# Layer-1 differential softmax normalised after the value product, and output-projection chunks re-spread over the last attention steps

A Trainium2 kernel in raw Bass, reviewed for correctness before it was run.

## The reference

~~~python
import math
import jax, jax.numpy as jnp
from jax import lax
import numpy as np
D_MODEL = 1024
BATCH = 1
SEQ = 256
DEPTH = 2
N_MIXERS = 2
HEAD_DIM = 64
MEM_LEN = 256
MEM_HEADS = 4
MIX_HEADS = D_MODEL // HEAD_DIM - MEM_HEADS
SWA_Q_HEADS = MIX_HEADS
SWA_KV_HEADS = MIX_HEADS // 4
WINDOW = 128
BLOCK = 128
DIFF_HEADS = MIX_HEADS // 2
DIFF_V_DIM = 2 * HEAD_DIM
N_EXPERTS = 64
TOP_K = 8
N_GROUPS = 8
TOPK_GROUPS = 4
EXPERT_HIDDEN = D_MODEL // 4
SHARED_HIDDEN = D_MODEL // 4
ROUTED_SCALE = 2.5
MOE_BLOCK = 256
DN_ALPHA = (2.0 * DEPTH) ** 0.25
DN_BETA = (8.0 * DEPTH) ** -0.25
LN_EPS = 1e-5
NEG = -1e30
kernel_name = 'hybrid_swa_sink_diffattn_memxattn_moe_deepnorm'
def alibi_slopes(n):
    def pow2_slopes(m):
        start = 2.0 ** (-8.0 / m)
        return [start ** (i + 1) for i in range(m)]
    if (n & (n - 1)) == 0:
        s = pow2_slopes(n)
    else:
        c = 2 ** int(math.floor(math.log2(n)))
        s = pow2_slopes(c) + pow2_slopes(2 * c)[0::2][: n - c]
    return jnp.asarray(np.array(s, dtype=np.float32))
def layer_norm(x, g, b):
    xf = x.astype(jnp.float32)
    mu = jnp.mean(xf, axis=-1, keepdims=True)
    var = jnp.mean(jnp.square(xf - mu), axis=-1, keepdims=True)
    y = (xf - mu) * lax.rsqrt(var + LN_EPS) * g.astype(jnp.float32) + b.astype(jnp.float32)
    return y.astype(x.dtype)
def rms_norm(x, g):
    xf = x.astype(jnp.float32)
    y = xf * lax.rsqrt(jnp.mean(jnp.square(xf), axis=-1, keepdims=True) + LN_EPS)
    return (y * g.astype(jnp.float32)).astype(x.dtype)
def swa_sink_attention(q, k, v, sinks, slopes):
    B, S = q.shape[:2]
    nb = S // BLOCK
    g = SWA_Q_HEADS // SWA_KV_HEADS
    qb = q.reshape(B, nb, BLOCK, SWA_KV_HEADS, g, HEAD_DIM)
    kb = k.reshape(B, nb, BLOCK, SWA_KV_HEADS, HEAD_DIM)
    vb = v.reshape(B, nb, BLOCK, SWA_KV_HEADS, HEAD_DIM)
    shift = lambda t: jnp.concatenate([jnp.zeros_like(t[:, :1]), t[:, :-1]], axis=1)
    kk = jnp.concatenate([shift(kb), kb], axis=2)
    vv = jnp.concatenate([shift(vb), vb], axis=2)
    qi = jnp.arange(BLOCK)[:, None]
    kj = jnp.arange(2 * BLOCK)[None, :]
    dist = qi - kj + BLOCK
    kpos = (jnp.arange(nb)[:, None] - 1) * BLOCK + jnp.arange(2 * BLOCK)[None, :]
    valid = ((dist >= 0) & (dist < WINDOW))[None] & (kpos >= 0)[:, None, :]
    s = jnp.einsum('bnqhgd,bnkhd->bnhgqk', qb, kk).astype(jnp.float32) * (HEAD_DIM ** -0.5)
    s = s - slopes.reshape(SWA_KV_HEADS, g)[:, :, None, None] * dist.astype(jnp.float32)
    s = jnp.where(valid[None, :, None, None], s, NEG)
    sink = sinks.astype(jnp.float32).reshape(SWA_KV_HEADS, g)[None, None, :, :, None, None]
    m = jnp.maximum(jnp.max(s, axis=-1, keepdims=True), sink)
    p = jnp.exp(s - m)
    p = p / (jnp.sum(p, axis=-1, keepdims=True) + jnp.exp(sink - m))
    out = jnp.einsum('bnhgqk,bnkhd->bnqhgd', p.astype(v.dtype), vv)
    return out.reshape(B, S, SWA_Q_HEADS * HEAD_DIM)
def diff_attention(q, k, v, lam, slopes):
    B, S = q.shape[:2]
    nb = S // BLOCK
    qblocks = jnp.swapaxes(q.reshape(B, nb, BLOCK, DIFF_HEADS, 2, HEAD_DIM), 0, 1)
    kpos = jnp.arange(S)
    def one_block(args):
        qblk, n = args
        qpos = n * BLOCK + jnp.arange(BLOCK)
        dist = qpos[:, None] - kpos[None, :]
        s = jnp.einsum('bqhcd,bkhcd->bhcqk', qblk, k).astype(jnp.float32) * (HEAD_DIM ** -0.5)
        s = s - slopes[None, :, None, None, None] * dist.astype(jnp.float32)
        s = jnp.where(dist >= 0, s, NEG)
        p = jax.nn.softmax(s, axis=-1)
        a = p[:, :, 0] - lam * p[:, :, 1]
        return jnp.einsum('bhqk,bkhe->bqhe', a.astype(v.dtype), v)
    out = lax.map(one_block, (qblocks, jnp.arange(nb)))
    return jnp.swapaxes(out, 0, 1).reshape(B, S, DIFF_HEADS, DIFF_V_DIM)
def memory_attention(q, mem, w_kv):
    B, S = q.shape[:2]
    kv = mem @ w_kv
    km, vm = jnp.split(kv, 2, axis=-1)
    km = km.reshape(B, MEM_LEN, MEM_HEADS, HEAD_DIM)
    vm = vm.reshape(B, MEM_LEN, MEM_HEADS, HEAD_DIM)
    s = jnp.einsum('bshd,bmhd->bhsm', q, km).astype(jnp.float32) * (HEAD_DIM ** -0.5)
    p = jax.nn.softmax(s, axis=-1)
    out = jnp.einsum('bhsm,bmhd->bshd', p.astype(vm.dtype), vm)
    return out.reshape(B, S, MEM_HEADS * HEAD_DIM)
def moe_ffn(x, w_router, router_bias, w_gate, w_up, w_down, ws_gate, ws_up, ws_down):
    B, S, D = x.shape
    n = B * S
    xt = x.reshape(n, D)
    aff = jax.nn.sigmoid((xt @ w_router).astype(jnp.float32))
    sel = aff + router_bias.astype(jnp.float32)
    per_group = N_EXPERTS // N_GROUPS
    gscore = jnp.sum(lax.top_k(sel.reshape(n, N_GROUPS, per_group), 2)[0], axis=-1)
    gidx = lax.top_k(gscore, TOPK_GROUPS)[1]
    gmask = jnp.sum(jax.nn.one_hot(gidx, N_GROUPS, dtype=jnp.float32), axis=1) > 0
    emask = jnp.repeat(gmask, per_group, axis=1)
    eidx = lax.top_k(jnp.where(emask, sel, -jnp.inf), TOP_K)[1]
    gates = jnp.take_along_axis(aff, eidx, axis=-1)
    gates = gates / jnp.sum(gates, axis=-1, keepdims=True) * ROUTED_SCALE
    nk = n * TOP_K
    flat_e = eidx.reshape(-1)
    flat_t = jnp.repeat(jnp.arange(n, dtype=jnp.int32), TOP_K)
    flat_g = gates.reshape(-1)
    order = jnp.argsort(flat_e)
    se, st, sg = flat_e[order], flat_t[order], flat_g[order]
    counts = jnp.bincount(flat_e, length=N_EXPERTS)
    padded = (counts + MOE_BLOCK - 1) // MOE_BLOCK * MOE_BLOCK
    starts = jnp.cumsum(counts) - counts
    pends = jnp.cumsum(padded)
    pstarts = pends - padded
    dest = pstarts[se] + (jnp.arange(nk) - starts[se])
    n_rows = (nk + N_EXPERTS * (MOE_BLOCK - 1) + MOE_BLOCK - 1) // MOE_BLOCK * MOE_BLOCK
    n_blocks = n_rows // MOE_BLOCK
    row_t = jnp.full((n_rows,), n, jnp.int32).at[dest].set(st)
    row_g = jnp.zeros((n_rows,), jnp.float32).at[dest].set(sg)
    block_e = jnp.clip(jnp.searchsorted(pends, jnp.arange(n_blocks) * MOE_BLOCK, side='right'), 0, N_EXPERTS - 1)
    x_pad = jnp.concatenate([xt, jnp.zeros((1, D), xt.dtype)], axis=0)
    def expert_block(args):
        rows, e = args
        xb = x_pad[rows]
        h = jax.nn.silu(xb @ w_gate[e]) * (xb @ w_up[e])
        return h @ w_down[e]
    yb = lax.map(expert_block, (row_t.reshape(n_blocks, MOE_BLOCK), block_e)).reshape(n_rows, D)
    routed = jax.ops.segment_sum(yb * row_g[:, None].astype(yb.dtype), row_t, num_segments=n + 1)[:n]
    shared = (jax.nn.silu(xt @ ws_gate) * (xt @ ws_up)) @ ws_down
    return (routed + shared).reshape(B, S, D)
def setup_inputs(seed: int = 0) -> dict:
    key = jax.random.key(seed)
    ks = jax.random.split(key, 24)
    D = D_MODEL
    n_a = (DEPTH + 1) // 2
    n_b = DEPTH // 2
    sd = D ** -0.5
    nrm = lambda k, shape, scale: jax.random.normal(k, shape, jnp.float32) * scale
    qa, kva = SWA_Q_HEADS * HEAD_DIM, SWA_KV_HEADS * HEAD_DIM
    qb, vb = DIFF_HEADS * 2 * HEAD_DIM, DIFF_HEADS * DIFF_V_DIM
    mq = MEM_HEADS * HEAD_DIM
    w_in_a = jnp.concatenate([nrm(ks[0], (n_a, D, qa + kva), sd),
                              nrm(ks[1], (n_a, D, kva), sd * DN_BETA),
                              nrm(ks[2], (n_a, D, mq), sd)], axis=-1)
    w_in_b = jnp.concatenate([nrm(ks[3], (n_b, D, 2 * qb), sd),
                              nrm(ks[4], (n_b, D, vb), sd * DN_BETA),
                              nrm(ks[5], (n_b, D, mq), sd)], axis=-1)
    w_mem_kv = jnp.concatenate([nrm(ks[6], (DEPTH, D, mq), sd),
                                nrm(ks[7], (DEPTH, D, mq), sd * DN_BETA)], axis=-1)
    return {
        'x': nrm(ks[8], (BATCH, SEQ, D), 1.0),
        'mem': nrm(ks[9], (BATCH, MEM_LEN, D), 1.0),
        'w_in_a': w_in_a,
        'sinks': nrm(ks[10], (n_a, SWA_Q_HEADS), 0.5),
        'w_in_b': w_in_b,
        'lambda_qk': nrm(ks[11], (n_b, 4, HEAD_DIM), 0.1),
        'subln_g': 1.0 + nrm(ks[12], (n_b, DIFF_V_DIM), 0.02),
        'w_mem_kv': w_mem_kv,
        'w_out': nrm(ks[13], (DEPTH, D, D), sd * DN_BETA),
        'ln_g': 1.0 + nrm(ks[14], (DEPTH, 2, D), 0.02),
        'ln_b': nrm(ks[15], (DEPTH, 2, D), 0.02),
        'w_router': nrm(ks[16], (DEPTH, D, N_EXPERTS), sd),
        'router_bias': nrm(ks[17], (DEPTH, N_EXPERTS), 0.01),
        'w_gate': nrm(ks[18], (DEPTH, N_EXPERTS, D, EXPERT_HIDDEN), sd),
        'w_up': nrm(ks[19], (DEPTH, N_EXPERTS, D, EXPERT_HIDDEN), sd),
        'w_down': nrm(ks[20], (DEPTH, N_EXPERTS, EXPERT_HIDDEN, D), EXPERT_HIDDEN ** -0.5 * DN_BETA),
        'w_shared_gate': nrm(ks[21], (DEPTH, D, SHARED_HIDDEN), sd),
        'w_shared_up': nrm(ks[22], (DEPTH, D, SHARED_HIDDEN), sd),
        'w_shared_down': nrm(ks[23], (DEPTH, SHARED_HIDDEN, D), SHARED_HIDDEN ** -0.5 * DN_BETA),
    }
def reference(x, mem, w_in_a, sinks, w_in_b, lambda_qk, subln_g, w_mem_kv, w_out, ln_g, ln_b,
              w_router, router_bias, w_gate, w_up, w_down, w_shared_gate, w_shared_up, w_shared_down):
    B, S, D = x.shape
    slopes_a = alibi_slopes(SWA_Q_HEADS)
    slopes_b = alibi_slopes(DIFF_HEADS)
    qa, kva = SWA_Q_HEADS * HEAD_DIM, SWA_KV_HEADS * HEAD_DIM
    qb, vb = DIFF_HEADS * 2 * HEAD_DIM, DIFF_HEADS * DIFF_V_DIM
    for i in range(DEPTH):
        j = i // N_MIXERS
        if i % N_MIXERS == 0:
            h = x @ w_in_a[j]
            q, k, v, q_mem = jnp.split(h, [qa, qa + kva, qa + 2 * kva], axis=-1)
            mix = swa_sink_attention(q.reshape(B, S, SWA_Q_HEADS, HEAD_DIM),
                                     k.reshape(B, S, SWA_KV_HEADS, HEAD_DIM),
                                     v.reshape(B, S, SWA_KV_HEADS, HEAD_DIM),
                                     sinks[j], slopes_a)
        else:
            h = x @ w_in_b[j]
            q, k, v, q_mem = jnp.split(h, [qb, 2 * qb, 2 * qb + vb], axis=-1)
            lam_init = 0.8 - 0.6 * math.exp(-0.3 * i)
            lp = lambda_qk[j].astype(jnp.float32)
            lam = jnp.exp(jnp.sum(lp[0] * lp[1])) - jnp.exp(jnp.sum(lp[2] * lp[3])) + lam_init
            o = diff_attention(q.reshape(B, S, DIFF_HEADS, 2, HEAD_DIM),
                               k.reshape(B, S, DIFF_HEADS, 2, HEAD_DIM),
                               v.reshape(B, S, DIFF_HEADS, DIFF_V_DIM), lam, slopes_b)
            mix = (rms_norm(o, subln_g[j]) * (1.0 - lam_init)).reshape(B, S, vb)
        mem_out = memory_attention(q_mem.reshape(B, S, MEM_HEADS, HEAD_DIM), mem, w_mem_kv[i])
        y = jnp.concatenate([mix, mem_out], axis=-1) @ w_out[i]
        x = layer_norm(DN_ALPHA * x + y, ln_g[i, 0], ln_b[i, 0])
        f = moe_ffn(x, w_router[i], router_bias[i], w_gate[i], w_up[i], w_down[i],
                    w_shared_gate[i], w_shared_up[i], w_shared_down[i])
        x = layer_norm(DN_ALPHA * x + f, ln_g[i, 1], ln_b[i, 1])
    return x
_drawn_inputs = setup_inputs
def setup_inputs(seed=0):
    import zlib
    import numpy as np
    out = dict(_drawn_inputs(seed))
    spreads = {}
    factors = {'sinks': 2.99, 'subln_g': 3.894}
    for name, (base, spread) in spreads.items():
        noise = np.random.default_rng([zlib.crc32(name.encode()), seed]).standard_normal(out[name].shape)
        drawn = base * np.exp(spread * noise) if base else spread * noise
        out[name] = __import__('jax').numpy.asarray(drawn.astype(out[name].dtype))
    for name, factor in factors.items():
        out[name] = (out[name] * factor).astype(out[name].dtype)
    return out
~~~

## The kernel before

This version passed the check below.

Parts that the change does not touch are left out, as marked.

~~~python
import math
from contextlib import ExitStack
import numpy as np
import concourse.bass as bass
from concourse import mybir
F32 = mybir.dt.float32
BF16 = mybir.dt.bfloat16
F32R = mybir.dt.float32r
I32 = mybir.dt.int32
ALU = mybir.AluOpType
ACT = mybir.ActivationFunctionType
AX_X = mybir.AxisListType.X
P = 128
D = 1024
SEQ = 256
MEM = 256
HD = 64
DEPTH = 2
MEM_HEADS = 4
MIX_HEADS = D // HD - MEM_HEADS
KV_HEADS = MIX_HEADS // 4
DIFF_HEADS = MIX_HEADS // 2
NE = 64
NGROUP = 8
PER_GROUP = NE // NGROUP
TOPK_GROUPS = 4
HID = D // 4
ROUTED_SCALE = 2.5
ALPHA = (2.0 * DEPTH) ** 0.25
LN_EPS = 1e-5
SCALE = HD ** -0.5
WINDOW = 128
KV_COLS = 2 * KV_HEADS * HD
KT = D // P
TT = SEQ // P
FT = HID // P
SLOTS = 64
TILE_SLOTS = SLOTS // TT
NO_SLOT = 1.0e6
RING = 4
SLOT_F32 = 3 * KT * HID
PAIRS = NE // 2
UNROLL = RING // 2
STEPS = PAIRS // UNROLL
OCTET = 8
OCT_PAIRS = OCTET // 2
OCTETS = NE // OCTET
RES_PAIR = 16
RES_STEP = RES_PAIR // UNROLL
RES_OCTET = RES_PAIR // OCT_PAIRS
HEADS_EARLY, HEADS_LATE = slice(0, 10), slice(10, 12)
MASKED = -1.0e32
BIG = 1.0e30
NBUF = 4
BATCH = 4
# ... lines 56 to 65 left out
def build_trunk(nc, x_in, mem_in, w_in_a, sinks, w_in_b, lambda_qk, subln_g, w_mem_kv, w_out, ln_g, ln_b,
# ... lines 67 to 94 left out
    HEADS_BASE = len(products[1]) - TT * DIFF_HEADS
# ... lines 96 to 117 left out
    with ExitStack() as ctx:
        def sb(name, shape, dt=F32):
            return ctx.enter_context(nc.sbuf_tensor(name, shape, dt))
        named = {}
        def sem(name):
            if name not in named:
                named[name] = ctx.enter_context(nc.semaphore(name))
# ... lines 125 to 217 left out
        banks = [ctx.enter_context(nc.psum_tensor(f"bank{i}", [P, 512], F32)) for i in range(8)]
# ... lines 219 to 325 left out
        IDENT = 2
        CONSTS = 15
        ROWS = (2, 5)
        WARM = (8, 3, 7)
        @block.sync
        def _(sp):
# ... lines 332 to 419 left out
            for l in range(DEPTH):
# ... lines 421 to 448 left out
                for n, k in enumerate(first_experts[l]):
                    if n == 1:
                        sp.wait_ge(sem("softened"), sum(len(jobs[i]) for i in range(l + 1)))
                        sp.dma_start(shared_wd, by_row_pair(ws_down[l])).then_inc(sem(f"shared_wd_landed_{l}"), 16)
                    used(sp, last_in[l, (expert_slot0[l] + k) % RING])
# ... lines 454 to 545 left out
        def _(pool):
# ... lines 547 to 553 left out
            step(pool.memset(ident[:], 0.0))
            step(pool.affine_select(out=ident[:], in_=ident[:], compare_op=ALU.not_equal, fill=1.0, base=0,
                                    pattern=[[-1, P]], channel_multiplier=1))
            step(pool.tensor_copy(ident_bf[:], ident[:]))
            step(pool.memset(ones[:], 1.0))
            step(pool.affine_select(out=before[:], in_=ones[:], compare_op=ALU.is_gt, fill=0.0, base=0,
                                    pattern=[[1, P]], channel_multiplier=-1))
            def distances():
                step(pool.iota(negdist[:], pattern=[[1, 2 * P]], base=-P, channel_multiplier=-1,
                               allow_small_or_imprecise_dtypes=True))
            distances()
            step(pool.affine_select(out=negdist[:], in_=negdist[:], compare_op=ALU.is_ge, fill=MASKED, base=P,
                                    pattern=[[-1, 2 * P]], channel_multiplier=1))
            step(pool.affine_select(out=negdist[:], in_=negdist[:], compare_op=ALU.is_ge, fill=MASKED,
                                    base=WINDOW - 1 - P, pattern=[[1, 2 * P]], channel_multiplier=-1))
            step(pool.iota(iota0[:], pattern=[[0, TT], [1, TILE_SLOTS]], base=1,
                           channel_multiplier=0, allow_small_or_imprecise_dtypes=True))
            step(pool.memset(own_block[:], 1.0))
            step(pool.affine_select(out=own_block[:], in_=own_block[:], compare_op=ALU.is_ge, fill=0.0, base=0,
                                    pattern=[[-TILE_SLOTS, 2 * TT], [0, 3]], channel_multiplier=1))
            step(pool.affine_select(out=own_block[:], in_=own_block[:], compare_op=ALU.is_ge, fill=0.0, base=TILE_SLOTS - 1,
                                    pattern=[[TILE_SLOTS, 2 * TT], [0, 3]], channel_multiplier=-1))
            step(pool.memset(lower[:], 1.0))
            step(pool.affine_select(out=lower[:], in_=lower[:], compare_op=ALU.is_gt, fill=0.0, base=0,
                                    pattern=[[1, NGROUP], [-1, NGROUP]], channel_multiplier=0))
            step(pool.memset(eps[:], LN_EPS))
            assert n == CONSTS
            for l in range(DEPTH):
                base = 0 if l == 0 else len(jobs[0])
                def sink(j):
                    kind, h, n, c = jobs[l][j]
                    if kind == "mem":
                        return
                    w = keys_of(jobs[l][j])
                    if j >= NBUF:
                        pool.wait_ge(sem("exped"), j - NBUF + 1)
                    pool.tensor_copy(score[j % NBUF][:, w:w + 1], sinkrow[:, h:h + 1]).then_inc(sem("sink_set"), 1)
                if l == 1:
                    pool.wait_ge(sem("normed"), TT + 1)
                    distances()
                if l == 0:
                    pool.wait_ge(sem("sinkrow"), 16)
                    sink(0)
                    sink(1)
                for j in range(len(jobs[l]) + 1):
                    if l == 0 and j + 2 < len(jobs[l]):
                        sink(j + 2)
                    if j >= 1:
                        kind, h, n, c = jobs[l][j - 1]
                        s, w = base + j - 1, keys_of(jobs[l][j - 1])
                        if kind == "self" and l == 1 and c == 1:
                            continue
                        pool.wait_ge(sem("rden"), s + 1)
                        old = j - 1 - NBUF
                        before_old = [m for m, q in enumerate(products[l]) if q <= old]
                        if s >= NBUF:
                            pool.wait_ge(sem("turning"), (0 if l == 0 else len(products[0])) + len(before_old))
                            pool.wait_ge(sem("softened"), s - 2)
                        pool.tensor_scalar(soft[s % NBUF][:, 0:w], prob[s % NBUF][:, 0:w], rden[:, j - 1:j], None, ALU.mult)\
                            .then_inc(sem("softened"), 1)
                t = TT - 1
                pool.wait_ge(sem("xhi"), TT * l + t + 1)
                pool.tensor_tensor(by_chunk(xhalf[:, 1, t, :]), by_column(x[:, t, :]), by_chunk(xhalf[:, 0, t, :].bitcast(F32)),
                                   ALU.subtract).then_inc(sem("xlo"), 1)
                pool.wait_ge(sem("xlo"), TT * (l + 1))
                pool.wait_ge(sem(f"routed_{l}"), 1)
                extra = pool.value_load(nround_i[0:1, l:l + 1], min_val=0, max_val=3)
                pool.wait_ge(sem(f"down_done_{l}"), extra * (2 * PAIRS) + (2 * RES_PAIR + 2))
                for t in range(TT):
                    hi, lo = (by_chunk(xhalf[:, part, t, :].bitcast(F32)) for part in range(2))
                    pool.tensor_tensor(by_column(x[:, t, :]), hi, lo, ALU.add).then_inc(sem("x_back"), 1)
        @block.tensor
        def _(pe):
# ... lines 627 to 649 left out
            for l in range(DEPTH):
# ... lines 651 to 676 left out
                y_begun = set()
                def out_part(n, cs):
                    t, half = n // 2, n % 2
                    g = G[l, f"y{n}"]
# ... lines 681 to 734 left out
                def filler_0(d):
# ... lines 736 to 747 left out
                    elif d == 4:
                        tiles("qm", wm, 0, xT, 14, 16)
                        landed(pe, (0, "memkv"))
                        memory_keys(0, 11)
                    elif d == 5:
                        memory_keys(11, 16)
                        memory_values(0, 9)
                    elif d == 6:
                        memory_values(9, 16)
                        headed(4 * 1 + 2)
                        out_part(0, (0, 1))
                    elif d == 7:
                        headed(4 * 4 + 2)
                        out_part(0, (2, 3, 4))
                        out_part(1, (0, 1, 2))
                    elif d == 8:
                        out_part(1, (3, 4))
                        headed(4 * 5 + 2)
                        out_part(0, (5,))
                        out_part(1, (5,))
                    elif d == 9:
                        pe.wait_ge(sem("score_read"), base + J)
                        headed(4 * 5 + 4)
                        out_part(2, (0, 1, 2, 3, 4, 5))
                        out_part(3, (0,))
                def filler_1(d):
                    if d == 0:
                        landed(pe, (1, "in0"))
                        tiles("q0", wq, 0, xT, 0, 16)
                    elif d == 1:
                        tiles("k1", wk, 256, xT, 0, 16)
                    elif d == 2:
                        landed(pe, (1, "in2"))
                        token_values("va", 0, 0)
                        token_values("vb", 1, 0)
                    elif d == 3:
                        tiles("q1", wq, 256, xT, 0, 16)
                    elif d == 4:
                        tiles("k4", wk, 512, xT, 0, 8, 1)
                        tiles("q4", wq, 512, xT, 0, 8, 1)
                    elif d == 5:
                        token_values("vc", 0, 1)
                        token_values("vd", 1, 1)
                    elif d == 6:
                        tiles("k5", wk, 640, xT, 0, 8, 1)
                        tiles("q5", wq, 640, xT, 0, 8, 1)
                    elif d == 7:
                        headed(8)
                        out_part(0, (6,))
                        out_part(1, (6,))
                    elif d == 8:
                        out_part(0, (7,))
                        out_part(1, (7,))
                    elif d == 9:
                        out_part(3, (6,))
                def filler_ahead(d):
                    if l == 0 and d == 2:
                        for n in range(4):
                            evacuated(pe, G[0, "mem"] + n)
                    elif l == 1 and d == 9:
                        pe.wait_ge(sem("score_read"), base + J)
                        out_part(2, (6, 7))
                filler = (filler_0, filler_1)[l]
                J = len(jobs[l])
                base = 0 if l == 0 else len(jobs[0])
                pbase = 0 if l == 0 else len(products[0])
                def scores(pair):
                    if pair[0] == 0:
                        for name in (("k0", "k1", "v", "q0"), ("km", "vm", "qm"))[l]:
                            evacuated(pe, G[l, name])
                    if l == 0 and pair[0] in (8, 16):
                        evacuated(pe, G[0, "q1" if pair[0] == 8 else "q2"])
                    elif l == 0 and pair[0] == 24:
                        evacuated(pe, G[0, "qm"])
                        evacuated(pe, G[0, "km"])
                    elif l == 1 and pair[0] in (8, 16, 24, 28):
                        tile = {8: "0", 16: "1", 24: "4", 28: "5"}[pair[0]]
                        evacuated(pe, G[1, "k" + tile])
                        evacuated(pe, G[1, "q" + tile])
                    if base + pair[0] > 0:
                        pe.wait_ge(sem("score_read"), base + batch_of(pair[0]) * BATCH)
                    for j in pair:
                        kind, h, n, c = jobs[l][j]
                        if kind == "mem":
                            lo, tile, ktile, q, kk = (h % 2) * HD, h // 2, h // 2, qmT, kmT
                        elif l == 0:
# ... lines 834 to 836 left out
                        w = keys_of(jobs[l][j])
                        pe.matmul(score_at(base + j, w), q[lo:lo + HD, tile, n * P:(n + 1) * P], kk[lo:lo + HD, ktile, 0:w],
                                  start=True, stop=True).then_inc(sem("scored"), 1)
                def turn(j):
                    if j not in products[l]:
                        return
                    s = base + j
                    pe.wait_ge(sem("softened"), s + 1)
                    if batch_of(j) > 0 or l > 0:
                        pe.wait_ge(sem("turned"), pbase + first_product(l, j))
                    for t in range(keys_of(jobs[l][j]) // P):
                        last = pe.transpose(turn_at(l, j, t), soft[s % NBUF][:, t * P:(t + 1) * P], ident[:])
                    last.then_inc(sem("turning"), 1)
                def values(pair):
                    if l == 0 and pair[0] == 24:
                        evacuated(pe, G[0, "vm"])
                    elif l == 1 and pair[0] in (8, 10, 20, 22):
                        evacuated(pe, G[1, {8: "va", 10: "vb", 20: "vc", 22: "vd"}[pair[0]]])
                    pair = [j for j in pair if j in products[l]]
# ... lines 856 to 860 left out
                    for t in range(nt):
                        for i, j in enumerate(pair):
                            kind, h, n, c = jobs[l][j]
                            dst, probs = value_at(l, j), softT[(m0 + i) % BATCH][:, t, :]
                            if kind == "mem" or l == 0:
                                lo = (h % 2) * HD
                                col = h * HD if kind == "mem" else (h // 4) * HD
                                vv = vm if kind == "mem" else v
                                last = pe.matmul(dst[lo:lo + HD, :], vv[:, t, col:col + HD], probs, start=(t == 0), stop=(t == nt - 1))
                            else:
                                last = pe.matmul(dst, probs, v[:, t, h * P:(h + 1) * P], start=(t == 0), stop=(t == nt - 1))
                            if t == nt - 1:
                                last.then_inc(sem("valued"), 1)
                batches = [[(j, j + 1) for j in range(b, b + BATCH, 2)] for b in range(0, J, BATCH)]
                for d in range(len(batches) + 2):
                    filler_ahead(d)
                    if d >= 2:
                        for pair in batches[d - 2]:
                            for j in pair:
                                turn(j)
                    filler(d)
                    if d >= 2:
                        for pair in batches[d - 2]:
                            values(pair)
                    if d < len(batches):
                        for pair in batches[d]:
                            scores(pair)
                if l == 0:
                    headed(6 * 4 + 4 + 2)
                    out_part(0, (6, 7))
                    out_part(1, (6, 7))
                    headed(len(products[l]))
                    out_part(2, (6, 7))
                    out_part(3, (1, 2, 3, 4, 5))
                    turn_x(l, "xr0", 4 * l, 0, 0)
                    out_part(3, (6, 7))
                else:
                    g = G[l, "heads"]
                    def turn_heads(n):
                        bank_free(pe, g + n)
                        for c in range(4):
                            h, t = (4 * n + c) // 2, c % 2
                            pe.wait_ge(sem("heads_normed"), 4 * n + c + 1)
                            last = pe.transpose(bank_at(g + n)[:, c * P:(c + 1) * P], heads[:, t, h * P:(h + 1) * P], ident[:])
                        last.then_inc(sem("group"), 1)
                    headed(len(products[l]) - 1)
                    turn_heads(0)
                    out_part(3, (7,))
                    turn_heads(1)
                    for n in range(2):
                        evacuated(pe, g + n)
                        out_part(0, (2 * n, 2 * n + 1))
                    headed(len(products[l]))
                    turn_heads(2)
                    out_part(1, (0, 1, 2, 3))
                    evacuated(pe, g + 2)
                    out_part(0, (4, 5))
                    out_part(1, (4, 5))
                    out_part(2, range(6))
                    out_part(3, (0, 1))
                    turn_x(l, "xr0", 4 * l, 0, 0)
                    out_part(3, (2, 3, 4, 5))
                it = (l, "shared")
                wgu = expert_view(slot_of[it])[0]
                def shared_part(t, j, ks=range(KT)):
                    for k in ks:
                        last = pe.matmul(shared_gu[t][j], xT[:, k, t * P:(t + 1) * P], wgu[:, k, j, :],
# ... lines 928 to 1115 left out
                def unit(r, o, j, place=3, last=False, kept=False, kept_before=False, shared=None):
                    O = r * OCTETS + o
                    U = O * OCT_PAIRS + j
# ... lines 1119 to 1185 left out
        def _(act):
# ... lines 1187 to 1200 left out
            for l in range(DEPTH):
# ... lines 1202 to 1237 left out
                if l == 1:
                    act.wait_ge(sem("lam_sum"), 1)
                    act.activation(lamv[:, 2:4], lamv[:, 0:2], ACT.Exp).then_inc(sem("lam_exp"), 1)
                base = 0 if l == 0 else len(jobs[0])
                pbase = 0 if l == 0 else len(products[0])
                J = len(jobs[l])
                def exps(j):
                    s = base + j
                    w = keys_of(jobs[l][j])
                    act.wait_ge(sem("biased"), s + 1)
                    if s >= NBUF:
                        act.wait_ge(sem("softened"), s - NBUF + 1)
                    w += l == 0 and jobs[l][j][0] == "self"
                    act.activation(prob[s % NBUF][:, 0:w], score[s % NBUF][:, 0:w], ACT.Exp, bias=negmax[:, j:j + 1],
                                   accum_out=rowsum[:, j:j + 1]).then_inc(sem("exped"), 1)
                def turned(j):
                    if j not in products[l]:
                        return
                    m = pbase + products[l].index(j)
                    nt = keys_of(jobs[l][j]) // P
                    act.wait_ge(sem("turning"), pbase + last_product(l, j))
                    if batch_of(j) > 0 or l > 0:
                        act.wait_ge(sem("valued"), pbase + first_product(l, j))
                    c0 = (m - pbase - first_product(l, j)) // 2 * 256
                    copy(softT[m % BATCH][:, 0:nt, :], banks[6 + m % 2][:, c0:c0 + nt * P].rearrange("p (t n) -> p t n", n=P))\
                        .then_inc(sem("turned"), 1)
                def head_out(j):
                    if j not in products[l]:
                        return
                    kind, h, n, c = jobs[l][j]
                    m = pbase + products[l].index(j)
                    act.wait_ge(sem("valued"), pbase + last_product(l, j))
                    src = value_at(l, j)
                    if kind == "mem" or l == 0:
                        lo, tile = (h % 2) * HD, h // 2 + (MIX_HEADS // 2 if kind == "mem" else 0)
                        last = copy(mixT[lo:lo + HD, tile, n * P:(n + 1) * P], src[lo:lo + HD, :])
                    else:
                        copy(heads[:, n, h * P:(h + 1) * P], src)
                        act.wait_ge(sem("headed"), m)
                        last = act.activation(square, src, ACT.Square, accum_out=hsq[:, TT * h + n:TT * h + n + 1])
                    last.then_inc(sem("headed"), 1)
                last_d = J // BATCH
                for d in range(last_d + 2):
                    ready = range(BATCH * (d - 2), BATCH * (d - 1))
                    if d >= 2:
                        for j in ready:
                            turned(j)
                    if 1 <= d <= last_d:
                        for j in range(BATCH * (d - 1), BATCH * d):
                            exps(j)
                    fillers_out(d)
                    if d >= 2:
                        for j in ready:
                            head_out(j)
                    if l == 1 and d >= last_d:
                        part = (HEADS_EARLY, HEADS_LATE)[d - last_d]
                        act.wait_ge(sem("headed"), pbase + part.stop + HEADS_BASE)
                        act.activation(hstd[:, part], hsq[:, part], ACT.Sqrt, bias=eps[:], scale=1.0 / (2 * HD)).then_inc(sem("head_std"), 1)
                if l == 1:
                    g = G[l, "heads"] + 1
                    filled(act, g)
                    copy(mixT[:, 2:4, :], bank_of(g, 2, SEQ)).then_inc(read, 1)
# ... lines 1300 to 1313 left out
                filled(act, g)
                act.activation(rsc[:], bank_of(g, TT, NE), ACT.Exp, scale=-1.0).then_inc(read, 1)
                for t in range(TT):
                    act.wait_ge(sem((f"shared_gu_{l}", f"shared_gated_{l}")[t]), 1)
# ... lines 1318 to 1329 left out
                def y_out(U, j):
                    act.wait_ge(s_("gcol_ready"), U + 2)
                    for half in range(2):
                        act.wait_ge(s_("down_done"), 2 * U + half + 1)
                        act.activation(yhalf[:, 0, half * 512:half * 512 + 512], yb[half][:], ACT.Copy, scale=gcol[:, j:j + 1])\
                           .then_inc(s_("y_first"), 1)
                def y_end(r, U):
                    act.wait_ge(s_("gcol_ready"), U + 2)
                    act.wait_ge(s_("down_done"), 2 * U + 1)
                    act.activation(yhalf[:, 0, 0:512], yb[0][:], ACT.Copy, scale=gcol[:, OCT_PAIRS - 1:OCT_PAIRS]).then_inc(s_("y_first"), 1)
                    act.wait_ge(s_("end_ready"), r + 1)
                    act.activation(yend[0], yend_bank[0], ACT.Copy, scale=gcol[:, OCT_PAIRS - 1:OCT_PAIRS]).then_inc(s_("y_first"), 1)
                def gathered(O, bank_of_chunk=gather_bank):
                    for k in range(0, KT, 2):
# ... lines 1344 to 1348 left out
                def unit(r, o, j, first=False, last=False, shared=None):
                    O = r * OCTETS + o
                    U = O * OCT_PAIRS + j
# ... lines 1352 to 1387 left out
                act.wait_ge(sem("x_summed"), l + 1)
                act.activation(passed, x[:, 1, :], ACT.Copy, scale=-1.0 / D, accum_out=mv[:, 1, 0:1]).then_inc(sem("mean_less"), 1)
                norm_std(2 * l + 1, 0)
                act.wait_ge(sem("mean_less"), l + 1)
                act.activation(passed, x[:, 1, :], ACT.Square, bias=mv[:, 1, 0:1], accum_out=mv[:, 1, 1:2]).then_inc(sem("stats"), 1)
                act.wait_ge(sem("stats"), TT * (2 * l + 1) + 2)
                act.activation(std[:, 1, :], mv[:, 1, 1:2], ACT.Sqrt, scale=1.0 / D, bias=eps[:]).then_inc(sem("std"), 1)
        @block.vector
        def _(dve):
# ... lines 1397 to 1427 left out
            for l in range(DEPTH):
# ... lines 1429 to 1464 left out
                else:
                    dve.wait_ge(sem("const"), CONSTS + 1)
                    future = score[0][:, 0:2 * P]
                    link(dve.tensor_scalar(future, negdist[:], 0.0, MASKED, ALU.is_gt, ALU.mult))
                    link(dve.tensor_tensor(negdist[:], negdist[:], future, ALU.add))
                    dve.wait_ge(sem("rows"), ROWS[1] * 16)
                    link(dve.tensor_tensor(lamp[:], lamrow[:, 0:4:2, :], lamrow[:, 1:4:2, :], ALU.mult))
                    dve.tensor_reduce(lamv[:, 0:2], lamp[:], AX_X, ALU.add).then_inc(sem("lam_sum"), 1)
                    dve.wait_ge(sem("lam_exp"), 1)
                    dve.scalar_tensor_tensor(out=lamv[:, 4:5], in0=lamv[:, 3:4], scalar=-lam_init, in1=lamv[:, 2:3],
                                             op0=ALU.add, op1=ALU.subtract)
                    link(dve.tensor_scalar(sublnrow[:], sublnrow[:], 1.0 - lam_init, None, ALU.mult))
                base = 0 if l == 0 else len(jobs[0])
                pbase = 0 if l == 0 else len(products[0])
                J = len(jobs[l])
                def bias(j):
                    kind, h, n, c = jobs[l][j]
                    s, w = base + j, keys_of(jobs[l][j])
                    dve.wait_ge(sem("scored"), base + BATCH * (batch_of(j) + 1))
                    if s >= NBUF:
                        dve.wait_ge(sem("exped"), s - NBUF + 1)
                    src, dst = score_at(s, w), score[s % NBUF][:, 0:w]
                    if kind == "mem":
                        copy(dst, src).then_inc(sem("score_read"), 1)
                    else:
                        dve.scalar_tensor_tensor(out=dst, in0=negdist[:, (1 - n) * P:2 * P], scalar=slopes[l][h], in1=src,
                                                 op0=ALU.mult, op1=ALU.add).then_inc(sem("score_read"), 1)
                def maximum(j):
                    kind, h, n, c = jobs[l][j]
                    s, w = base + j, keys_of(jobs[l][j])
                    dst = score[s % NBUF][:, 0:w]
                    dve.wait_ge(sem("score_read"), s + 1)
                    if kind == "self" and l == 0:
                        dve.wait_ge(sem("sink_set"), j + 1)
                        dst = score[s % NBUF][:, 0:w + 1]
                    dve.tensor_reduce(negmax[:, j:j + 1], dst, AX_X, ALU.max, negate=True).then_inc(sem("biased"), 1)
                def soften(j):
                    kind, h, n, c = jobs[l][j]
                    s, w = base + j, keys_of(jobs[l][j])
                    col = slice(j, j + 1)
                    dve.wait_ge(sem("exped"), s + 1)
                    dve.reciprocal(rden[:, col], rowsum[:, col]).then_inc(sem("rden"), 1)
                    if kind == "self" and l == 1 and c == 1:
                        dve.wait_ge(sem("rden"), s + 1)
                        link(dve.tensor_tensor(rden[:, col], rden[:, col], lamv[:, 4:5], ALU.mult))
                        dve.wait_ge(sem("turning"), pbase + len([q for q in products[l] if q <= j - NBUF]))
                        dve.wait_ge(sem("softened"), s)
                        dve.scalar_tensor_tensor(out=soft[s % NBUF][:, 0:w], in0=prob[s % NBUF][:, 0:w], scalar=rden[:, col],
                                                 in1=soft[(s - 1) % NBUF][:, 0:w], op0=ALU.mult, op1=ALU.add)\
                           .then_inc(sem("softened"), 1)
                for d in range(J // BATCH + 1):
                    if d >= 1:
                        a, b, c, e = range(BATCH * (d - 1), BATCH * d)
                        for j in (a, b, c, e):
                            bias(j)
                        for j in (a, b, c, e):
                            maximum(j)
                        for j in (a, b, c, e):
                            soften(j)
                    fillers_out(d)
                if l == 1:
                    def norm_heads(part, late):
                        dve.wait_ge(sem("headed"), pbase + part.stop + HEADS_BASE)
                        dve.wait_ge(sem("head_std"), 1 + late)
                        link(dve.reciprocal(hrstd[:, part], hstd[:, part]))
                        for c in range(part.start, part.stop):
                            h, t = c // TT, c % TT
                            hd = heads[:, t, h * P:(h + 1) * P]
                            dve.scalar_tensor_tensor(out=hd, in0=hd, scalar=hrstd[:, c:c + 1], in1=sublnrow[:],
                                                     op0=ALU.mult, op1=ALU.mult).then_inc(sem("heads_normed"), 1)
                            if c == 7:
                                take(copy, mixT[:, 0:2, :], "heads", 2, SEQ, 0)
                    norm_heads(HEADS_EARLY, 0)
                    norm_heads(HEADS_LATE, 1)
                    take(copy, mixT[:, 4:6, :], "heads", 2, SEQ, 2)
                for n in range(4):
                    t, half = n // 2, n % 2
                    g = G[l, f"y{n}"]
                    filled(dve, g)
                    xs = x[:, t, half * 512:half * 512 + 512]
                    dve.scalar_tensor_tensor(out=xs, in0=xs, scalar=ALPHA, in1=bank_at(g)[:], op0=ALU.mult, op1=ALU.add)\
                       .then_inc(read, 1)
                    evacuated(dve, g)
# ... lines 1548 to 1559 left out
                dve.tensor_copy(slot_no[:], iota0[:]).then_inc(sem(f"slots_set_{l}"), 1)
                dve.sem_inc(sem(f"shared_rest_{l}"), 1)
                dve.sem_inc(sem(f"gcol_ready_{l}"), 1)
                dve.sem_inc(sem(f"xg_dve_{l}"), 1)
                dve.sem_inc(sem(f"hot_used_{l}"), 2)
                dve.sem_inc(sem(f"gathered_{l}"), 1)
                dve.wait_ge(sem("rows"), ROWS[l] * 16)
                evacuated(dve, G[l, "logit"])
                link(dve.tensor_scalar(aff[:], rsc[:], 1.0, None, ALU.add))
                link(dve.reciprocal(aff[:], aff[:]))
                link(dve.tensor_tensor(sel[:], aff[:], biasrow[:, l:l + 1, :].broadcast_to([P, TT, NE]), ALU.add))
                for t in range(TT):
                    for n in range(NGROUP):
                        last = dve.max(top2[:, t, n, :], sel[:, t, n * PER_GROUP:(n + 1) * PER_GROUP])
                link(last)
                link(dve.tensor_tensor(gsc[:], top2[:, :, :, 0], top2[:, :, :, 1], ALU.add))
                this = gsc[:].rearrange("p t (g o) -> p t g o", o=1).broadcast_to([P, TT, NGROUP, NGROUP])
                other = gsc[:].rearrange("p t (o g) -> p t o g", o=1).broadcast_to([P, TT, NGROUP, NGROUP])
# ... lines 1578 to 1648 left out
                def slot_gates(U, j):
                    dve.wait_ge(s_("back_ready"), U + 2)
                    dve.scalar_tensor_tensor(out=slot_parts[:].rearrange("p b i -> p (b i)"), in0=banks[1][:, 128:140], scalar=1.0,
                                             in1=own_block[:].rearrange("p b i -> p (b i)"), op0=ALU.mult, op1=ALU.mult,
                                             accum_out=gcol[:, j:j + 1]).then_inc(s_("gcol_ready"), 1)
                def hidden(U):
                    dve.wait_ge(s_("silu"), U + 1)
                    dve.wait_ge(s_("hidden"), U + 1)
                    dve.tensor_tensor(hidrow, sg, up_bank[:, 0:HID], ALU.mult).then_inc(s_("h_ready"), 1)
                def y_out(U, j):
                    dve.wait_ge(s_("gcol_ready"), U + 2)
# ... lines 1660 to 1665 left out
                def y_end(U):
# ... lines 1667 to 1671 left out
                    dve.wait_ge(s_("down_done"), 2 * U + 2)
                    dve.tensor_scalar(yend[1], yend_bank[1], gcol[:, OCT_PAIRS - 1:OCT_PAIRS], None, ALU.mult).then_inc(s_("y_parted"), 1)
                def unit(r, o, j, first=False, last=False):
                    O = r * OCTETS + o
                    U = O * OCT_PAIRS + j
                    b = j % 2
                    if last:
                        y_out(U - 1, (j - 1) % OCT_PAIRS)
                        hidden(U)
                        dve.memset(hsrow, 0.0).then_inc(s_("shared_rest"), 1)
                        dve.tensor_scalar(slot_no[:], slot_no[:], float(TILE_SLOTS), None, ALU.add).then_inc(s_("slots_set"), 1)
                        one_hot8(O + 1, 0, r + 1)
                        one_hot(U + 1, 0, 0, r + 1)
# ... lines 1685 to 1722 left out
_INS = ["x", "mem", "w_in_a", "sinks", "w_in_b", "lambda_qk", "subln_g", "w_mem_kv", "w_out", "ln_g", "ln_b", "w_router",
        "router_bias", "w_gate", "w_up", "w_down", "w_shared_gate", "w_shared_up", "w_shared_down"]
def kernel(**inputs):
# ... lines 1726 to 1729 left out
    for name in _INS:
        a = np.ascontiguousarray(inputs[name])
        arrays[f"in_{name}"] = a
        args.append(nc.dram_tensor(f"in_{name}", a.shape, mybir.dt.from_np(a.dtype), kind="ExternalInput").ap())
    out = nc.dram_tensor("out_x", (1, SEQ, D), F32, kind="ExternalOutput").ap()
# ... lines 1735 to 1738 left out
~~~

## The change

In layer 1 the GpSimd pass that normalises the first softmax component is removed. VectorE now combines the two unnormalised exponentials, with the second weighted by rowsum0/rowsum1 times minus lambda. ScalarE applies 1/rowsum0 per query row when it evacuates the head and when it accumulates its squares. The chunks of the output projection for the second token tile are spread differently around step 9 so that TensorE has work while it waits for softmax results.

~~~diff
--- before.py
+++ after.py
@@ -600,9 +600,9 @@
                         sink(j + 2)
                     if j >= 1:
                         kind, h, n, c = jobs[l][j - 1]
                         s, w = base + j - 1, keys_of(jobs[l][j - 1])
-                        if kind == "self" and l == 1 and c == 1:
+                        if kind == "self" and l == 1:
                             continue
                         pool.wait_ge(sem("rden"), s + 1)
                         old = j - 1 - NBUF
                         before_old = [m for m, q in enumerate(products[l]) if q <= old]
@@ -765,12 +765,10 @@
                         headed(4 * 5 + 2)
                         out_part(0, (5,))
                         out_part(1, (5,))
                     elif d == 9:
-                        pe.wait_ge(sem("score_read"), base + J)
                         headed(4 * 5 + 4)
-                        out_part(2, (0, 1, 2, 3, 4, 5))
-                        out_part(3, (0,))
+                        out_part(2, (1, 2, 3))
                 def filler_1(d):
                     if d == 0:
                         landed(pe, (1, "in0"))
                         tiles("q0", wq, 0, xT, 0, 16)
@@ -798,16 +796,19 @@
                     elif d == 8:
                         out_part(0, (7,))
                         out_part(1, (7,))
                     elif d == 9:
-                        out_part(3, (6,))
+                        out_part(2, (7,))
                 def filler_ahead(d):
                     if l == 0 and d == 2:
                         for n in range(4):
                             evacuated(pe, G[0, "mem"] + n)
+                    elif l == 0 and d == 9:
+                        pe.wait_ge(sem("score_read"), base + J)
+                        out_part(2, (0,))
                     elif l == 1 and d == 9:
                         pe.wait_ge(sem("score_read"), base + J)
-                        out_part(2, (6, 7))
+                        out_part(2, (6,))
                 filler = (filler_0, filler_1)[l]
                 J = len(jobs[l])
                 base = 0 if l == 0 else len(jobs[0])
                 pbase = 0 if l == 0 else len(products[0])
@@ -885,14 +886,15 @@
                     if d < len(batches):
                         for pair in batches[d]:
                             scores(pair)
                 if l == 0:
+                    out_part(2, (4, 5))
                     headed(6 * 4 + 4 + 2)
                     out_part(0, (6, 7))
                     out_part(1, (6, 7))
                     headed(len(products[l]))
                     out_part(2, (6, 7))
-                    out_part(3, (1, 2, 3, 4, 5))
+                    out_part(3, (0, 1, 2, 3, 4, 5))
                     turn_x(l, "xr0", 4 * l, 0, 0)
                     out_part(3, (6, 7))
                 else:
                     g = G[l, "heads"]
@@ -902,8 +904,9 @@
                             h, t = (4 * n + c) // 2, c % 2
                             pe.wait_ge(sem("heads_normed"), 4 * n + c + 1)
                             last = pe.transpose(bank_at(g + n)[:, c * P:(c + 1) * P], heads[:, t, h * P:(h + 1) * P], ident[:])
                         last.then_inc(sem("group"), 1)
+                    out_part(3, (6,))
                     headed(len(products[l]) - 1)
                     turn_heads(0)
                     out_part(3, (7,))
                     turn_heads(1)
@@ -1271,11 +1274,11 @@
                     if kind == "mem" or l == 0:
                         lo, tile = (h % 2) * HD, h // 2 + (MIX_HEADS // 2 if kind == "mem" else 0)
                         last = copy(mixT[lo:lo + HD, tile, n * P:(n + 1) * P], src[lo:lo + HD, :])
                     else:
-                        copy(heads[:, n, h * P:(h + 1) * P], src)
+                        act.activation(heads[:, n, h * P:(h + 1) * P], src, ACT.Copy, scale=rden[:, j - 1:j])
                         act.wait_ge(sem("headed"), m)
-                        last = act.activation(square, src, ACT.Square, accum_out=hsq[:, TT * h + n:TT * h + n + 1])
+                        last = act.activation(square, src, ACT.Square, scale=rden[:, j - 1:j], accum_out=hsq[:, TT * h + n:TT * h + n + 1])
                     last.then_inc(sem("headed"), 1)
                 last_d = J // BATCH
                 for d in range(last_d + 2):
                     ready = range(BATCH * (d - 2), BATCH * (d - 1))
@@ -1503,15 +1506,17 @@
                     s, w = base + j, keys_of(jobs[l][j])
                     col = slice(j, j + 1)
                     dve.wait_ge(sem("exped"), s + 1)
                     dve.reciprocal(rden[:, col], rowsum[:, col]).then_inc(sem("rden"), 1)
+                    if kind == "self" and l == 1 and c == 0:
+                        dve.sem_inc(sem("softened"), 1)
                     if kind == "self" and l == 1 and c == 1:
                         dve.wait_ge(sem("rden"), s + 1)
-                        link(dve.tensor_tensor(rden[:, col], rden[:, col], lamv[:, 4:5], ALU.mult))
+                        link(dve.scalar_tensor_tensor(out=rden[:, col], in0=rden[:, col], scalar=rowsum[:, j - 1:j], in1=lamv[:, 4:5],
+                                                      op0=ALU.mult, op1=ALU.mult))
                         dve.wait_ge(sem("turning"), pbase + len([q for q in products[l] if q <= j - NBUF]))
-                        dve.wait_ge(sem("softened"), s)
                         dve.scalar_tensor_tensor(out=soft[s % NBUF][:, 0:w], in0=prob[s % NBUF][:, 0:w], scalar=rden[:, col],
-                                                 in1=soft[(s - 1) % NBUF][:, 0:w], op0=ALU.mult, op1=ALU.add)\
+                                                 in1=prob[(s - 1) % NBUF][:, 0:w], op0=ALU.mult, op1=ALU.add)\
                            .then_inc(sem("softened"), 1)
                 for d in range(J // BATCH + 1):
                     if d >= 1:
                         a, b, c, e = range(BATCH * (d - 1), BATCH * d)
~~~

## The check

The check is the build for the chip, then a run in the instruction-level simulator with its race detector on. The run must end, and the outputs must be finite and agree with the reference within bounds. The ways it can end:

A. it passes
B. a data race: two accesses to the same memory (SBUF, PSUM or DRAM) that nothing orders, a PSUM bank conflict among them
C. a semaphore race: a wait that different increments can meet, or an increment or clear that is not ordered with a wait and can change what the wait sees
D. deadlock or hang: instructions wait on each other for ever, whether the build finds the cycle, the simulator stops, or the run times out
E. NaN or inf turns up in an output or on the way
F. wrong values: finite, but they differ from the reference by more than the check allows
G. a read of memory that was never written or still holds another tile's data, or an access out of bounds
H. the build refuses the kernel: no space, an operand or instruction that the hardware rules do not allow, or a check of the builder such as low-precision accumulation
I. the chip stops the program with an error

## The review, before the run

**Numerics.** `lamv[:, 4:5]` holds -lambda. The new `soft` is prob0 + prob1·(rden1·rowsum0·(-lambda)), and multiplying by rden0 restores p0 - lambda·p1. Layer-1 self value products use `probs` as the stationary operand, so their partitions are queries, and `scale=rden[:, j - 1:j]` has the right axis. The Square is scaled too, so `hsq` keeps its meaning. Row sums lie between 1 and 256, so there is no overflow.

**Operands.** Copy with a per-partition scale already exists in `y_out`. `rden[:, j-1]` is written before the combine and is not rewritten during the layer. It reaches ScalarE through `softened`, `turning`, `turned` and `valued`.

**Pool to VectorE handover on `softened`.** Layer 1 has mem jobs 0–7 (GpSimd) and self jobs 8–31, with base 32. The first VectorE `sem_inc` is job 8. It waits for `exped` 41. ScalarE runs `exps(8)` only after `turned(7)`, which needs TensorE's `turn(7)`, which waits for `softened` 40. All 40 earlier increments therefore precede it. Safe.

**Reuse of `prob`.** Job 9 now reads `prob[(s - 1) % NBUF]`. `exps(12)` overwrites that buffer, and its `softened` wait is only for 41, which job 8's bare increment supplies. ScalarE passes `turned(11)` first, however, so `turn(11)` has seen 44 and both combines are finished. Safe through the batch order.

**Reuse of `soft`.** `dve.wait_ge(sem("turning"), ...)` still guards each slot, and the c=0 slots are no longer used. The removed wait on `softened` guarded data that is no longer read.

**Inside one batch: the place of least trust.** In jobs 8–11 the increments are meant to run in this order:
- 41: `dve.sem_inc` of job 8.
- 42: completion of job 9's combine.
- 43: `dve.sem_inc` of job 10.
- 44: completion of job 11's combine.

TensorE's `turn(9)` waits for 42 through `pe.wait_ge(sem("softened"), s + 1)`. VectorE issues job 9's combine, waits for `exped` 43, issues `reciprocal` for job 10, and then runs `dve.sem_inc(sem("softened"), 1)`. No wait between them covers the combine, and `exps(10)` needs only `softened` 39.

The Trainium skill's PSUM page says that semaphore operations run on the sequencer, which waits for earlier instructions to be dispatched, not completed. The bare increment of job 10 can then be the 42nd, while the 128-column combine of job 9 is still writing `soft[1]`. The wait for 42 can be met by {8, 9} or by {8, 10}. The same holds at 46, 50 and so on, for the first pair of every self batch.

The old code had no such gap. GpSimd's increment for job 10 followed `rden` 43, which completes behind job 9's combine in VectorE's FIFO. The other visible `sem_inc` calls are presets issued before the engine increments of their semaphores, so they give no precedent. The version survives only if the simulator keeps `sem_inc` behind earlier VectorE completions.

**Total count.** Each self job still adds one, so SP's wait for 64 needs every increment and is unambiguous. No count is short, so nothing hangs.

**Projection chunks.** Layer 0 y2 gets 0; 1–3; 4–5; 6–7. y3 gets 0–5; 6–7. Layer 1 y2 gets 6; 7; 0–5. y3 gets 6; 7; 0–1; 2–5. Every chunk occurs once and each group's final chunk is unchanged.

**Early start of y2.** At step 9 `headed(22)` has already been awaited. Chunk 0 of tile 1 needs 4. The later chunks 1–3 follow `headed(24)`. The `score_read` wait still precedes the reuse of the bank, and those reads do not depend on `turn(28..31)`, so moving the wait ahead makes no cycle. In layer 1, `headed(8)` covers chunks 6 and 7.

**Other.** No new storage or shape appears, and no uninitialised column is read.

Chances: A 0.35, B 0.10, C 0.47, D 0.02, E 0.01, F 0.02, G 0.01, H 0.01, I 0.01.

Forecast: C

## The result

The version failed with a semaphore race.

~~~text
SemaphoreRace: PE (I-4643) waits for semaphore $122 softened >= 42, which can be met by DVE (I-9980) (incremented it to 41), DVE (I-9987) (incremented it to 42) and also by DVE (I-9980) (incremented it to 41), DVE (I-9987) (incremented it to 42), DVE (I-9990) (incremented it to 43), DVE (I-9997) (incremented it to 44): on hardware the wait may pass after either.
~~~

## The repair

A later version passed the same check. Against the failing version:

~~~diff
--- before.py
+++ after.py
@@ -1501,28 +1501,27 @@
                         dve.wait_ge(sem("sink_set"), j + 1)
                         dst = score[s % NBUF][:, 0:w + 1]
                     dve.tensor_reduce(negmax[:, j:j + 1], dst, AX_X, ALU.max, negate=True).then_inc(sem("biased"), 1)
                 def soften(j):
                     kind, h, n, c = jobs[l][j]
                     s, w = base + j, keys_of(jobs[l][j])
                     col = slice(j, j + 1)
                     dve.wait_ge(sem("exped"), s + 1)
                     dve.reciprocal(rden[:, col], rowsum[:, col]).then_inc(sem("rden"), 1)
-                    if kind == "self" and l == 1 and c == 0:
-                        dve.sem_inc(sem("softened"), 1)
                     if kind == "self" and l == 1 and c == 1:
                         dve.wait_ge(sem("rden"), s + 1)
                         link(dve.scalar_tensor_tensor(out=rden[:, col], in0=rden[:, col], scalar=rowsum[:, j - 1:j], in1=lamv[:, 4:5],
                                                       op0=ALU.mult, op1=ALU.mult))
                         dve.wait_ge(sem("turning"), pbase + len([q for q in products[l] if q <= j - NBUF]))
+                        dve.wait_ge(sem("softened"), s - 1)
                         dve.scalar_tensor_tensor(out=soft[s % NBUF][:, 0:w], in0=prob[s % NBUF][:, 0:w], scalar=rden[:, col],
                                                  in1=prob[(s - 1) % NBUF][:, 0:w], op0=ALU.mult, op1=ALU.add)\
-                           .then_inc(sem("softened"), 1)
+                           .then_inc(sem("softened"), 2)
                 for d in range(J // BATCH + 1):
                     if d >= 1:
                         a, b, c, e = range(BATCH * (d - 1), BATCH * d)
                         for j in (a, b, c, e):
                             bias(j)
                         for j in (a, b, c, e):
                             maximum(j)
                         for j in (a, b, c, e):
                             soften(j)
~~~

## Which parts matter

Each of these was run through the same check:

- only the part of the repair at lines 1510 to 1511 (from `if kind == "self" and l == 1 and c == 0:`) of the failing version: deadlocked ("DeadlockException: Deadlock detected! / simulate(): machine quiescent with 9 timeline(s) still parked — deadlock: /   core 0 I-10017: parked on SemWait { wait: SyncWait { sync_type: semaphore, id: 188, ant_name: Some("exped"), wait_mode: sem_ge_imm, wait_value: Some(45), wait_reg: None }, receive_overhead_ns: 7 }")
- only the part of the repair at lines 1517 to 1519 (from `dve.scalar_tensor_tensor(out=soft[s % NBUF][:, 0:w], in0=prob[s % NBUF`) of the failing version: failed with a semaphore race, as before

## Why

**The lines.** VectorE raises `softened` in two ways in layer 1. For each c=0 job it runs a bare increment:

`if kind == "self" and l == 1 and c == 0:`
`dve.sem_inc(sem("softened"), 1)`

For each c=1 job the increment is attached to the combine that writes `soft[s % NBUF]`. The change also dropped the old `dve.wait_ge(sem("softened"), s)`, which stood before the combine and ordered it after the earlier increments.

**Counting it out.** Layer 0 has 32 jobs. Layer 1's jobs 0–7 are memory jobs, so `softened` stands at 40 when the first self job begins. In code order VectorE then raises it four times:
- 41: the bare increment of job 8
- 42: the combine of job 9
- 43: the bare increment of job 10
- 44: the combine of job 11

The tool's four numbers are spaced 7, 3 and 7. That fits the instructions in `soften`, if `link` adds one wait. So I-9980 and I-9990 are the bare increments, and I-9987 and I-9997 the combines.

TensorE's `turn(9)` has `pe.wait_ge(sem("softened"), s + 1)` with s = 41, which is the wait for 42. It means "job 9's combine has finished".

Between that combine and the bare increment of job 10 stand only the wait for `exped` 43 and a `reciprocal`. Neither holds VectorE's sequencer until the combine has finished. The wait for 42 is therefore tied to no single set of increments, which is the race reported.

**The repair.** It deletes the bare increment and lets the combine add 2. The count is still 42 after job 9 and 44 after job 11, and the waits in `turn` keep their values. Each pair now has one increment, attached to the instruction that produces the data. The new `dve.wait_ge(sem("softened"), s - 1)` holds job 9's combine until GpSimd's 40 are in, and job 11's until 42.

This is a cure, because 42 now implies the finished combine. It also strengthens `exps(12)`, which waits for 41 before overwriting the buffer that job 9's combine reads. Before, the bare increment of job 8 supplied 41. Now only that combine can.

**What the part runs decide.**
- Deleting the bare increment alone deadlocks. In code order VectorE's `soften(12)` waits for `exped` 45. ScalarE would supply it in `exps(12)`, but only after `turned(11)`. That needs TensorE's `turn(11)`, which waits for `softened` 44. With one increment per pair the count stops at 42.
- Changing only the combine's part leaves the bare increment, and the race remains.

So the bare increment causes the race, and the increment of 2 makes up the count.

The re-spread `out_part` calls, ScalarE's `scale=rden[:, j - 1:j]` and the dropped GpSimd pass all remain in the passing version. They are not the cause.

**Not settled.** No run is shown of the repair without its new wait, so whether the check needs that line is open (not run). Nor is it said whether the second part run included it, since its range is named from the `scalar_tensor_tensor` line just below. Why the tool lists all four increments as the other way to meet 42, and not jobs 8 and 10 alone, is not shown.

## On a chip

Yes, it could do harm: the Trainium skill's PSUM page says that semaphore operations run on the sequencer, which waits only for earlier instructions to be dispatched. Job 10's bare increment could then bring `softened` to 42 while job 9's combine is still writing, and TensorE could transpose old or half-written `soft[1]`. No chip run is shown, so how often this would happen is unknown.

## The review in hindsight

The forecast of C was right, and the step that decided it was counting the four increments of one batch by who makes them. The review asked what lies between job 9's combine and the next increment: "No wait between them covers the combine". It then saw that the old GpSimd increment had been held back by `rden` 43, while a bare `dve.sem_inc` is not. It named the same wait, TensorE's for 42, that the tool reports.

One detail differs. The review expected the other way to meet the wait to be "{8, 10}", while the tool lists the increments to 41, 42, 43 and 44. The review's claim that the race recurs at 46 and 50 is not shown by any run, since the tool names one wait.

It closed the reuse of `prob` through the batch order. No run tests that separately, though the repair makes that guard direct.

## What to carry to other kernels

When a pass is removed and its semaphore count is kept up by a bare increment, ask which finished work each value still stands for. An increment on the sequencer does not show that earlier instructions of its engine have completed, unless a wait that covers them or a drain comes before it. Where one instruction now does the work of two, it can carry both counts, as here; check the total and the order of the increments, because deleting the filler alone starved the waits and deadlocked here. Before dropping a wait as guarding unread data, check whether it also kept increments in order.
